# A change to a kernel

A Trainium2 kernel in raw Bass. Each change is traced through the code before it is run; then its result is given, and at the end why.

## The inputs

From the reference program:

~~~python
D_MODEL = 1024
BATCH = 1
SEQ = 512
DEPTH = 1
DEC_BATCH = 8
DEC_SEQ = 1
PAST_LEN = 4096
PAGE_SIZE = 128
N_META = 16
RWKV_WIDTH = D_MODEL // 2
RWKV_HEAD_DIM = 64
RWKV_HEADS = RWKV_WIDTH // RWKV_HEAD_DIM
DECAY_LORA = 64
AAA_LORA = 64
GATE_LORA = 128
SHIFT_WIDTH = 3 * RWKV_WIDTH + DECAY_LORA + AAA_LORA + GATE_LORA
LNX_EPS = 64e-5
RET_WIDTH = D_MODEL // 2
RET_HEADS = 4
RET_KEY_DIM = RET_WIDTH // RET_HEADS
RET_VAL_DIM = RET_WIDTH // RET_HEADS
RET_CHUNK = 128
ROPE_BASE = 10000.0
IN_WIDTH = SHIFT_WIDTH + 4 * RET_WIDTH + 2 * D_MODEL
N_GROUPS = 4
EXPERTS_PER_GROUP = 4
N_EXPERTS = N_GROUPS * EXPERTS_PER_GROUP
TOP_K = 2
EXPERT_FF = 256
RMS_EPS = 1e-6
kernel_name = "rwkv7_retention_hier_moe_step"
F32 = jnp.float32
_drawn_inputs = setup_inputs
def setup_inputs(seed: int = 0) -> dict:
    key = jax.random.key(seed)
    ks = jax.random.split(key, 40)
    n = lambda i, shape, s: jax.random.normal(ks[i], shape, F32) * s
    L = DEPTH
    return {
        'x_prompt': n(0, (BATCH, SEQ, D_MODEL), 1.0),
        'x_sample': n(1, (DEC_BATCH, DEC_SEQ, D_MODEL), 1.0),
        'state_wkv': n(2, (L, DEC_BATCH, RWKV_HEADS, RWKV_HEAD_DIM, RWKV_HEAD_DIM), 1.0),
        'state_shift': n(3, (L, DEC_BATCH, SHIFT_WIDTH), 1.0),
        'state_ret': n(4, (L, DEC_BATCH, RET_HEADS, RET_KEY_DIM, RET_VAL_DIM), 0.5),
        'meta_tokens': n(5, (N_META, D_MODEL), 1.0),
        'norm1_g': 1.0 + n(6, (L, D_MODEL), 0.05),
        'w_in': n(7, (L, D_MODEL, IN_WIDTH), D_MODEL ** -0.5),
        'shift_mu': jax.random.uniform(ks[8], (L, SHIFT_WIDTH), F32),
        'decay_w0': jax.random.uniform(ks[9], (L, RWKV_WIDTH), F32, -6.0, 1.0),
        'decay_up': n(10, (L, DECAY_LORA, RWKV_WIDTH), 0.1),
        'aaa_a0': n(11, (L, RWKV_WIDTH), 0.1),
        'aaa_up': n(12, (L, AAA_LORA, RWKV_WIDTH), 0.5 * AAA_LORA ** -0.5),
        'gate_up': n(13, (L, GATE_LORA, RWKV_WIDTH), GATE_LORA ** -0.5),
        'k_k': 0.85 + n(14, (L, RWKV_WIDTH), 0.05),
        'k_a': 1.0 + n(15, (L, RWKV_WIDTH), 0.05),
        'r_k': n(16, (L, RWKV_HEADS, RWKV_HEAD_DIM), 0.1),
        'lnx_w': 1.0 + n(17, (L, RWKV_WIDTH), 0.05),
        'lnx_b': n(18, (L, RWKV_WIDTH), 0.01),
        'w_branch_a': n(19, (L, RWKV_WIDTH, D_MODEL), RWKV_WIDTH ** -0.5),
        'w_branch_b': n(20, (L, RET_WIDTH, D_MODEL), RET_WIDTH ** -0.5),
        'w_out': n(21, (L, D_MODEL, D_MODEL), D_MODEL ** -0.5),
        'norm2_g': 1.0 + n(22, (L, D_MODEL), 0.05),
        'router_group_w': n(23, (L, D_MODEL, N_GROUPS), D_MODEL ** -0.5),
        'router_group_b': n(24, (L, N_GROUPS), 0.01),
        'router_expert_w': n(25, (L, D_MODEL, N_EXPERTS), D_MODEL ** -0.5),
        'router_expert_b': n(26, (L, N_EXPERTS), 0.01),
        'expert_w_gate': n(27, (L, N_EXPERTS, D_MODEL, EXPERT_FF), D_MODEL ** -0.5),
        'expert_w_up': n(28, (L, N_EXPERTS, D_MODEL, EXPERT_FF), D_MODEL ** -0.5),
        'expert_w_down': n(29, (L, N_EXPERTS, EXPERT_FF, D_MODEL), EXPERT_FF ** -0.5),
        'final_norm_g': 1.0 + n(30, (D_MODEL,), 0.05),
    }
def setup_inputs(seed=0):
    import zlib
    import numpy as np
    out = dict(_drawn_inputs(seed))
    spreads = {}
    factors = {'lnx_b': 5.41, 'router_group_b': 7.312, 'router_expert_b': 8.0}
    for name, (base, spread) in spreads.items():
        noise = np.random.default_rng([zlib.crc32(name.encode()), seed]).standard_normal(out[name].shape)
        drawn = base * np.exp(spread * noise) if base else spread * noise
        out[name] = jnp.asarray(drawn.astype(out[name].dtype))
    for name, factor in factors.items():
        out[name] = (out[name] * factor).astype(out[name].dtype)
    return out
~~~

## The kernel

This version passes the check below. Parts that the changes do not touch are left out, as marked.

~~~python
import math
from contextlib import ExitStack
import numpy as np
import concourse.bass as bass
from concourse import mybir
F32 = mybir.dt.float32
I32 = mybir.dt.int32
BF16 = mybir.dt.bfloat16
ALU = mybir.AluOpType
ACT = mybir.ActivationFunctionType
AX = mybir.AxisListType
P = 128
D = 1024
KD = D // P
META, SEQ, NB = 16, 512, 8
TP = META + SEQ
T = TP + NB
HT = T // 2
PAST = 4096
NP = 4
RH = 4
C = 64
CHUNKS = [(c * C, min(C, TP - c * C)) for c in range((TP + C - 1) // C)]
# ... lines 24 to 40 left out
LATE = 3
SHIFT_TILES = 14
RET0, GA0, GB0 = 14, 30, 38
# ... lines 44 to 48 left out
_n = 0
# ... lines 50 to 55 left out
_n = 0
# ... lines 57 to 112 left out
for _h in range(RH):
    for _r in range(2):
        _js = [j for j in range(TT) if j * P < RS[_r + 1]]
# ... lines 116 to 127 stand in the diff
VAR = [(0, NP, 0, HT), (NP, NP + 2, HT, SEQ), (6, 7, SEQ, T)]
HEADS = (12, 22, 32, 42)
# ... lines 130 to 136 left out
def order():
    def proj(m):
        return [("j_proj", m, 0), ("j_proj", m, 1)]
    def seven(n, after):
        out = []
        for i in range(SEVEN):
            out.append(("j_w", n, i))
            if i in BEHIND:
# ... lines 145 to 150 stand in the diff
    def then(b, *steps):
        behind.setdefault(b, []).extend(steps)
    at_k = [0, 2, 3, 5, 6, 8, 9, 10, 12]
    for h, b in enumerate(HEADS):
# ... lines 155 to 169 left out
    for h, at in enumerate(ORN):
        for hf in range(2):
# ... lines 172 to 175 left out
    for hf in range(2):
# ... lines 177 to 201 left out
        for hf in range(2):
# ... lines 203 to 210 left out
    for n in range(NRP, len(PAIRS)):
        after = {i: behind.get(SEVEN * (n - NRP) + i, []) for i in range(SEVEN)}
        after[6] = [("shift", PAIRS[n][0])] + after[6]
        if n > NRP:
            after[0] = [("shift", PAIRS[n - 1][1])] + after[0]
# ... lines 216 to 235 stand in the diff
            out.append(side.pop(0))
            made[0] = now[0]
            n -= 1
        return out
# ... lines 240 to 256 stand in the diff
        if c < 0:
            return [], [], [], [], []
# ... lines 259 to 261 left out
    bonus = []
# ... lines 263 to 265 left out
    def norms(g):
        n0, n1, _, _ = VAR[g]
        out = [("j_var", g)] + [("ln_r", g, i) for i in range(2 if g < 2 else 1)]
        for n in range(n0, n1):
            p0, p1, _, _ = UNITS[n]
# ... lines 271 to 276 stand in the diff
        r, sa, y, sb, st = solved(c)
# ... lines 278 to 285 stand in the diff
        s += ([("wk_e", c + 2)] if c + 2 < len(CHUNKS) else []) + take(2, 1)
        s += [("wk_x", c + 1, 4)] + y + take(1)
        s += [("wk_t", c + 1, 4)] + sb + prep(c + 2, ("wk_p", 0)) + take(2, 1)
        s += [("wk_x", c + 1, 8)] + st + prep(c + 2, ("wk_p", 1)) + take(2, 1)
# ... lines 290 to 297 stand in the diff
            side += norms(1)
        s += [("wk_t", c + 1, 8)] + prep(c + 2, ("wk_d", 0)) + take(1)
# ... lines 300 to 302 left out
    r, sa, _, _, st = solved(len(CHUNKS) - 1)
# ... lines 304 to 331 left out
    s += [("j_rst", h) for h in range(RH)]
    return s
STEPS = order()
# ... lines 335 to 350 stand in the diff
def hybrid_step(nc, I, O):
    with ExitStack() as ctx:
        E = ctx.enter_context
        sem_names = set()
        def sem(name):
            assert name not in sem_names
            sem_names.add(name)
            return E(nc.semaphore(name))
        NARENA = 51840
        arena = E(nc.sbuf_tensor("arena", [P, NARENA], F32))
        top = [0]
        def at(n, *dims, start=None):
            if start is None:
                start = top[0]
                top[0] += n
            assert start + n <= NARENA, (start, n)
            a = arena[:, start:start + n]
            if len(dims) == 2:
                return a.rearrange("p (a b) -> p a b", a=dims[0])
            if len(dims) == 3:
                return a.rearrange("p (a b c) -> p a b c", a=dims[0], b=dims[1])
            if len(dims) == 4:
                return a.rearrange("p (a b c d) -> p a b c d", a=dims[0], b=dims[1], c=dims[2])
            return a
# ... lines 375 to 383 left out
        wt = at(NW * 1024, NW, 8, P)
        ret_o = at(RH * T, RH, T)
        tmp = at(4 * T, 4, T)
        base = top[0]
        con1 = at(NCON - NKEEP)
        ret = at(16 * T, 16, T)
# ... lines 390 to 399 left out
        r_f = at(NP * T, NP, T)
        k_f = at(NP * T, NP, T)
# ... lines 402 to 406 left out
        b_f = at(NP * T, NP, T)
        kk_f = at(NP * T, NP, T)
# ... lines 409 to 426 left out
        st = at(2 * NP * C, 2, NP, C)
        stp = at(NP * C, NP, C)
        w_ba = [at(2048, KD // 2, NP, P, start=x) for x in (base - 4 * T - RH * T, raw0)]
# ... lines 430 to 435 left out
        mg0 = top[0]
        merged = at(KD * T, KD, T)
        sga = at(KD * T, KD, T)
        raws = [at(2 * (T + 1), 2, T + 1, start=x) for x in (mg0 + KD * T, raw0 - NP * T)]
        rot = at(T, start=mg0 + KD * T)
        k0, h0 = slice(0, KD // 2), KD // 2 * HT
        t1n, t2n, t4 = [at(h0, KD // 2, HT, start=mg0 + KD * T + 2 * (T + 1) + i * h0) for i in range(3)]
        top[0] = max(top[0], mg0 + KD * T + 2 * (T + 1) + 3 * h0)
        s4 = at(512, KD // 2, P, start=top1)
        t3 = at(h0, KD // 2, HT, start=top1 + 512)
        assert top1 + 512 + h0 <= smp0 - 2048
        SLOTS_AT = [u_end, mg0 + KD * T - 3072]
# ... lines 448 to 451 left out
        sh = at(SHIFT_TILES * 9, SHIFT_TILES, 9)
        eps = at(1)
        lnx_eps = at(1)
# ... lines 455 to 462 stand in the diff
            return kv[0:rows, h, 1, t0 * P:t1 * P].rearrange("p (t v) -> p t v", v=P)
        def halves(n):
            o = SLOTS_AT[(n + 1) % 2]
            a, b, s1, s2 = [at(w, w // P, P, start=o + x) for x, w in ((0, 1024), (1024, 1024), (2048, 512), (2560, 512))]
# ... lines 467 to 487 left out
        s_w = [sem(f"s_w{i}") for i in range(NW)]
        s_wp = [sem(f"s_wp{i}") for i in range(2)]
        s_sum = {i: sem(f"s_sum{i}") for i in range(2) if (len(ON_POOL) if i else len(ON_POOL) < len(PAIRS))}
        s_asm = sem("s_asm")
        s_job = sem("s_job")
# ... lines 493 to 498 left out
        s_u = sem("s_u")
        s_raw = sem("s_raw")
# ... lines 501 to 507 stand in the diff
        s_roq = sem("s_roq")
        s_od = sem("s_od")
        s_osq = sem("s_osq")
        s_on = sem("s_on")
# ... lines 512 to 520 left out
        s_ab = sem("s_ab")
# ... lines 522 to 549 left out
        def job_done(eng, step):
            eng.wait_ge(s_job, JOBS[step] + 1)
        def job_read(eng, step):
            b, n = SLOT[step]
            eng.wait_ge(s_free[b], n + 1)
        def job_ps(step, n=HT, rows=P):
            return bank(SLOT[step][0], n, rows)
        def cols(hf):
            return slice(hf * HT, (hf + 1) * HT)
        quarter = {"b11": u[:, 0:KD // 2, cols(0)], "b12": u[:, 0:KD // 2, cols(1)],
                   "b21": u[:, KD // 2:KD, cols(0)], "b22": u[:, KD // 2:KD, cols(1)]}
        def summed_up(eng, n, k):
            on = int(n in ON_POOL)
            eng.wait_ge(s_sum[on], 4 * len([x for x in range(n) if (x in ON_POOL) == on]) + k + 1)
        def pair_sum(n, k):
            a, b, s1, s2 = halves(n)
            lo, hi = slice(0, KD // 2), slice(KD // 2, KD)
            return [(s1, b[:, lo], b[:, hi]), (s2, s1, a[:, lo]), (b[:, lo], b[:, lo], a[:, lo]), (s4, a[:, hi], s2)][k]
        def sum_ready(eng, n, k):
            if k == 0:
# ... lines 570 to 575 stand in the diff
                    eng.wait_ge(s_asm, 3 * n + 3)
                elif m == ab_[1]:
                    eng.wait_ge(s_asm, 3 * n + 2)
                    job_read(eng, ("j_w", n, 6))
# ... lines 580 to 582 left out
        def made(n, side, hf):
# ... lines 584 to 679 left out
        fs = E(nc.sbuf_tensor("fs", [P, TT + LATE + 1], F32))
# ... lines 681 to 855 left out
        def at_first(eng, s_, per, n):
            eng.wait_ge(s_, n)
# ... lines 858 to 860 left out
        def _(sp):
            def half_of_x(hf):
                for k in range(0, KD, 2):
                    sp.dma_start(u[:, k:k + 2, cols(hf)], I["x"][:, k:k + 2, cols(hf)]).then_inc(s_x[hf][k // 2], 16)
            half_of_x(0)
            half_of_x(1)
            sp.dma_start(con[:, 0:NFIRST], I["con"][:, 0:NFIRST]).then_inc(s_load, 16)
            sp.dma_start(vec, I["vec"]).then_inc(s_load, 16)
            def tables():
# ... lines 870 to 886 stand in the diff
                elif n == 1:
                    job_done(sp, ("j_proj", RET0 + RH, 1))
                else:
                    job_done(sp, ("j_w", n - 2, 6))
                for i in range(2):
                    sp.dma_start(halves(n)[i], I["w_in"][PAIRS[n][i]]).then_inc(s_wp[n % 2], 16)
            def turned(j):
                n = ROPES.index(j)
                if n:
# ... lines 896 to 902 stand in the diff
                sp.wait_ge(s_vb, h + 1)
                sp.dma_start(kv_dram[h, :, :, :], kv[:, h, :, 0:(TT - 1) * P]).then_inc(s_out, 16)
                sp.dma_start(kvt_dram[h, :, :, :], kv[0:LASTT, h, :, (TT - 1) * P:TT * P]).then_inc(s_out, 16)
            for i in range(2):
                sp.dma_start(wt[:, i], I["w_in"][RET0 + RH * i]).then_inc(s_w[i], 16)
            tables()
            pair(0)
            sp.dma_start(s_new, I["rets0"]).then_inc(s_rets, 16)
# ... lines 911 to 932 left out
            pair(8)
            sp.wait_ge(s_ph, 1)
# ... lines 935 to 945 stand in the diff
            sp.dma_start(O["wkvp"], st[:, NCH % 2]).then_inc(s_out, 16)
            sp.wait_ge(s_raw, 2 * SHIFT_TILES)
            sp.dma_start(O["shift"], sh).then_inc(s_out, 16)
# ... lines 949 to 960 stand in the diff
            sp.wait_ge(s_out, 16 * (4 + 2 * RH))
            for hf in range(2):
                job_read(sp, ("j_ba", 7, hf))
            sp.dma_start(g_row, I["gfrow"]).then_inc(d_ld, 16)
# ... lines 965 to 990 left out
        def _(pool):
            sums = 0
            for n in sorted(ON_POOL):
                for k in range(4):
                    sum_ready(pool, n, k)
                    nc.gpsimd.tensor_tensor(*pair_sum(n, k), ALU.add).then_inc(s_sum[1], 1)
                    sums += 1
                    pool.wait_ge(s_sum[1], sums)
# ... lines 999 to 1002 left out
        def _(pe):
            mm = nc.tensor.matmul
            def open_job(step):
                b, n = SLOT[step]
# ... lines 1007 to 1032 stand in the diff
                a, b, s1, s2 = halves(n)
                lo, hi = slice(0, KD // 2), slice(KD // 2, KD)
                if i == 0:
                    pe.wait_ge(s_wp[n % 2], 32 * (n // 2 + 1))
                if i in (2, 4, 5):
                    summed_up(pe, n, {2: 1, 4: 2, 5: 3}[i])
                if n == 0 and i in (2, 4, 6):
                    pe.wait_ge(s_u, 2 * KD + {2: 2, 4: 3, 6: 4}[i])
                w, x = [(a[:, lo], quarter["b11"]), (a[:, hi], quarter["b21"]), (s2, t2n), (s1, t1n), (b[:, lo], t3),
                        (s4, quarter["b22"]), (b[:, hi], t4)][i]
                for k in range(KD // 2):
                    last = mm(ps, w[:, k, :], x[:, k, :], start=(k == 0 and i in (0, 1, 3)), stop=(k == KD // 2 - 1),
                              skip_group_check=i not in (0, 1, 3))
                last.then_inc(s_job, 1)
            def positions(i):
                pe.wait_ge(d_sel, i + 1)
                for t in range(EARLY) if i == 0 else range(EARLY, TT + 1):
                    o = bank(6)[:, PS0 + NE * t:PS0 + NE * t + NE]
                    for q in range(min(t, TT - 1) + 1 if t < TT else TT):
                        last = mm(o, trib[:, :] if q == t else oneb[:, :], selb[:, q, :], start=(q == 0),
# ... lines 1053 to 1059 stand in the diff
                    ps = open_job(step)
                    for k in range(KD):
                        pe.wait_ge(s_sq if k % 2 == 0 else s_sqa, KD // 2 * step[2] + k // 2 + 1)
                        last = mm(ps, ones, merged[:, k, cols(step[2])], start=(k == 0), stop=(k == KD - 1))
                    last.then_inc(s_job, 1)
# ... lines 1065 to 1076 stand in the diff
                    if kind == "j_vt":
                        tile_made(pe, RET0 + 8 + h)
                    else:
                        pe.wait_ge(s_kq, ROPES.index(RH + h) + 1)
# ... lines 1081 to 1090 left out
                    last.then_inc(s_job, 1)
# ... lines 1092 to 1101 left out
                elif kind == "rs_b":
                    h = step[1]
                    pe.wait_ge(s_sn, h + 1)
                    pe.wait_ge(s_kq, ROPES.index(h) + 1)
# ... lines 1106 to 1109 left out
                elif kind == "j_ros":
# ... lines 1111 to 1113 left out
                    mm(job_ps(step, NB), o_smp[:, h, :], cc("fold"), start=True, stop=True).then_inc(s_job, 1)
                elif kind == "j_score":
# ... lines 1116 to 1118 left out
                    pe.wait_ge(s_kq, ROPES.index(RH + h) + 1)
                    mm(job_ps(step, i1 - i0, n), ret[:, 4 + h, j * P:j * P + n], ret[:, h, i0:i1],
                       start=True, stop=True).then_inc(s_job, 1)
# ... lines 1122 to 1134 left out
                elif kind == "j_orms":
                    ps = open_job(step)
                    pe.wait_ge(s_osq, step[1] + 1)
                    mm(ps, ones, tmp[:, step[1], cols(step[2])], start=True, stop=True).then_inc(s_job, 1)
                elif kind == "j_lora":
                    _, k, p, hf = step
                    ps = open_job(step)
# ... lines 1142 to 1144 left out
                    mm(ps, w[rows, p * P:(p + 1) * P], x[rows, cols(hf)], start=True, stop=True)\
                        .then_inc(s_job, 1)
                elif kind == "j_kks":
                    hf = step[1]
                    ps = open_job(step)
# ... lines 1150 to 1153 left out
                    last.then_inc(s_job, 1)
                elif kind == "j_kkb":
                    _, p, hf = step
                    ps = open_job(step)
# ... lines 1158 to 1162 left out
                    last.then_inc(s_job, 1)
                elif kind == "j_bon":
                    _, p, hf = step
                    ps = open_job(step)
                    pe.wait_ge(s_bont, p + 1)
# ... lines 1168 to 1174 stand in the diff
                    q = c % 2
                    pe.wait_ge(s_ab, c + 1)
# ... lines 1177 to 1186 left out
                    for i in range(2):
                        for p in range(NP):
                            for s in range(2):
                                _, _, full, part = wk(c, s)
# ... lines 1191 to 1203 left out
                    if c == 0:
                        pe.wait_ge(s_shift, SHIFT_TILES)
# ... lines 1206 to 1246 left out
                elif kind == "wk_r":
# ... lines 1248 to 1254 left out
                    for p in range(NP):
                        for s in range(2):
                            _, w, full, part = wk(c, s)
                            mm(psum[part, 3072 + 64 * p:3072 + 64 * p + 64], ar[full, q, p, 0, 0:w], st[full, q, p, :],
                               start=True, stop=False)
                        for s in range(2):
                            _, w, full, part = wk(c, s)
# ... lines 1262 to 1358 left out
                elif kind in ("j_ba", "j_out"):
# ... lines 1360 to 1362 left out
                    if kind == "j_ba":
                        pe.wait_ge(s_wp[m // 4], 16 * (len(PAIRS) + 1))
# ... lines 1365 to 1370 left out
                    last.then_inc(s_job, 1)
# ... lines 1372 to 1415 left out
                elif kind in ("ranked", "route"):
# ... lines 1417 to 1427 left out
                    def final_state(h):
# ... lines 1429 to 1432 left out
                        last.then_inc(s_job, 1)
# ... lines 1434 to 1448 left out
        def _(act):
# ... lines 1450 to 1457 left out
            def f(out, in_, fn=ACT.Copy, s=None, **kw):
                run(nc.scalar.activation(out, in_, fn, **kw), s)
            act.wait_ge(s_set, 2)
            f(dummy, eps, ACT.Sqrt)
            for step in STEPS:
                kind = step[0]
                free = s_free[SLOT[step][0]] if step in SLOT else None
# ... lines 1465 to 1468 left out
                if kind == "j_norm":
                    if step[2] == 0:
                        act.wait_ge(s_load, 32)
                    job_done(act, step)
                    f(tmp[:, 0, cols(step[2])], job_ps(step), ACT.Sqrt, scale=1.0 / D, bias=eps, s=free)
# ... lines 1474 to 1485 stand in the diff
                        act.wait_ge(s_asm, 3 * n - 3 + {0: 1, 2: 3, 3: 2}[i])
                    if n >= NRP and i == 1:
# ... lines 1488 to 1491 left out
                        else:
                            act.wait_ge(s_shift, 2 * (n - NRP) - 2)
# ... lines 1494 to 1496 left out
                elif kind == "shift":
                    m = step[1]
                    n, side = shift_at(m)
                    act.wait_ge(s_asm, 3 * n + (2 if side else 3))
# ... lines 1501 to 1534 left out
                elif kind == "lora_in":
                    act.wait_ge(s_load2, 80)
                    act.wait_ge(s_shift, 2)
                    f(wad[0:64, :], wad[0:64, :], ACT.Tanh, s=s_lin)
                    f(gd, gd, ACT.Sigmoid, s=s_lin)
                elif kind == "j_lora":
                    _, k, p, hf = step
                    job_done(act, step)
                    if (k, p, hf) == ("w", 0, 0):
                        act.wait_ge(s_on, RH)
# ... lines 1545 to 1552 left out
                elif kind == "wk_e":
# ... lines 1554 to 1558 left out
                    else:
                        act.wait_ge(s_ab, c)
# ... lines 1561 to 1566 left out
                elif kind in ("wk_a", "wk_k"):
# ... lines 1568 to 1570 left out
                    for i in (0, 1) if kind == "wk_a" else (2,):
                        act.wait_ge(s_px, 3 * c + i + 1)
                        for s in range(2):
# ... lines 1574 to 1576 left out
                            nc.scalar.activation(tok[c % 2][part, i, :, :], src, ACT.Copy).then_inc(s_toks if s else s_act, 1)
# ... lines 1578 to 1650 left out
        def _(dve):
# ... lines 1652 to 1663 left out
            def tt(out, a, b, op=ALU.mult, s=None):
                run(v.tensor_tensor(out, a, b, op), s)
# ... lines 1666 to 1673 left out
            for step in STEPS:
                kind = step[0]
                free = s_free[SLOT[step][0]] if step in SLOT else None
# ... lines 1677 to 1690 left out
                elif kind == "tk":
# ... lines 1692 to 1698 left out
                    else:
                        stt(t4, t2n, -1.0, q["b21"], ALU.mult, ALU.subtract, s=s_u)
                elif kind == "ws" and step[1] not in ON_POOL:
# ... lines 1702 to 1707 stand in the diff
                    job_read(dve, ("j_w", n, (0, 3, 2)[k]))
                    if k == 0 and n >= NRP + 2:
# ... lines 1710 to 1712 left out
                elif kind == "shift":
                    m = step[1]
                    n, side = shift_at(m)
                    dve.wait_ge(s_raw, 2 * SHIFT_ORDER.index(m) + 2)
# ... lines 1717 to 1719 left out
                elif kind == "gmul":
                    h = step[1]
                    dve.wait_ge(s_sig, h + 1)
                    tt(gsg[:, h, :], gsg[:, h, :], ret[:, 12 + h, :], s=s_on)
                elif kind == "gout":
                    h = step[1]
                    tt(ret_o[:, h, :], ret_o[:, h, :], gsg[:, h, :], s=s_on)
                elif kind == "rope":
# ... lines 1728 to 1734 stand in the diff
                    tt(x, tmp[:, 2, :], tmp[:, 3, :], ALU.add, s=s_kq)
                elif kind == "j_kt":
# ... lines 1737 to 1780 left out
                elif kind == "phase2":
                    dve.wait_ge(s_out, 16 * (1 + 2 * RH))
                    dve.wait_ge(s_att, len(RB))
                    ts(kept_mu, vec[:, VEC["mu"]:VEC["mu"] + SHIFT_TILES], -1.0, 1.0, ALU.mult, ALU.add)
                    for x in raws:
                        run(v.memset(x[:, :, 0:1], 0.0), s_ph if x is raws[1] else None)
# ... lines 1787 to 1792 stand in the diff
                    hf = step[2]
                    job_read(dve, ("j_orms", h, hf))
                    run(v.reciprocal(tmp[:, h, cols(hf)], tmp[:, h, cols(hf)]))
# ... lines 1796 to 1875 left out
                elif kind == "wk_t":
# ... lines 1877 to 1882 left out
                    ps = bank(5, 256).rearrange("t (a p k) -> t a p k", a=2, p=NP)
# ... lines 1884 to 1893 left out
                elif kind == "wk_s":
                    c = step[1]
                    q = c % 2
                    dve.wait_ge(s_ps, 2 * c + 1)
# ... lines 1898 to 1904 stand in the diff
                    p = step[1]
                    def tok_bc(a):
                        return bc(a[:, p, TP:T], 64)
                    w_, a1, a2 = ws[:, p], t1, t2
# ... lines 1909 to 1930 left out
                    else:
                        ps = job_ps(step, 512).rearrange("k (b v) -> k b v", b=NB)
# ... lines 1933 to 1975 left out
                elif kind == "j_ba":
                    _, m, hf = step
# ... lines 1978 to 1984 stand in the diff
                    tt(merged[:, m, cols(hf)], merged[:, m, cols(hf)], sga[:, m, cols(hf)], ALU.add, s=s_mg)
                elif kind == "j_out":
# ... lines 1987 to 2054 left out
        with nc.Fori(0, rounds) as r:
            def at_least(eng, s, per, n):
                assert n > 0
                eng.wait_ge(s, r * per + n)
# ... lines 2059 to 2293 left out
                    def tt(out, x, y, op, s):
                        v.tensor_tensor(out, x, y, op).then_inc(s, 1)
# ... lines 2296 to 2418 left out
    out["w_in"] = tiles(x["w_in"][0])
    out["w_bb"] = tiles(x["w_branch_b"][0])
    out["w_ba"] = tiles(x["w_branch_a"][0])
# ... lines 2422 to 2454 left out
~~~

## The check

Each version is built for the chip and then run in the instruction-level simulator with its race detector on. The run must end, and the outputs must be finite and agree with the reference within bounds. A version can fail by a data race, a semaphore race, a deadlock, NaN or inf, wrong values, a read of memory that it has not written, or a refusal by the build. The simulator fills memory that was never written with NaN and refuses most reads of bytes that still belong to an earlier tile. The race detector takes semaphore waits and drains, with what follows from them, as order. Queue order serves between TensorE's matmuls and transposes, except in the row-tile case below; on another engine it does not order a compute instruction's write after an earlier compute instruction's read, whatever the distance. It also counts as data races, when nothing orders them, two engines on one PSUM bank and 32-partition quadrant, reads included; two matmuls from different row tiles of one tiling mode into one bank and quadrant; and two Pool instructions in which different Q7 cores both read or both write the same 16 partitions, the cores being counted from each operand's start partition. A wait on an engine's compute instruction covers its earlier compute instructions. Most reads of SBUF or PSUM bytes last written under another tensor's name are refused, padding included.

## Change 1, to the kernel above

~~~diff
--- before.py
+++ after.py
@@ -116,12 +116,21 @@
         for _j in _js:
             RB.append((_h, _r, _j, max(RS[_r], _j * P), RS[_r + 1], _j == _js[0], _j == _js[-1]))
 NB_H = len(RB) // RH
-PARTS = {"j_proj": 4, "j_bb": 2}
+PARTS = {"j_f": 2, "j_bb": 2}
 PAIRS = [(RET0 + 8, RET0 + 1), (RET0 + 5, RET0 + 9), (RET0 + 2, RET0 + 6), (RET0 + 10, RET0 + 3),
          (RET0 + 7, RET0 + 11), (RET0 + 12, RET0 + 13), (RET0 + 14, RET0 + 15),
          (12, 13), (4, 5), (6, 7), (0, 1), (2, 3), (8, 9), (10, 11)]
 NRP = 7
 SEVEN = 7
+FILL = [(GB0 + 2 * j, GB0 + 2 * j + 1) for j in range(4)] + [(GA0 + 2 * j, GA0 + 2 * j + 1) for j in range(4)]
+GROUPS = [("f", 0), ("f", 1), ("f", 2), ("f", 3), ("b", 0), ("b", 1), ("b", 2), ("b", 3), ("b", 4), ("b", 5), ("f", 4),
+          ("f", 5), ("b", 6), ("f", 6), ("b", 7), ("f", 7)]
+WITH = {(1, 0): [("fs", 0)], (1, 1): [("fs", 1)], (3, 0): [("fs", 2), ("th", 0)], (4, 1): [("fs", 3)], (6, 0): [("th", 1)],
+        (6, 1): [("th", 2)]}
+FREE_AT = (0, 2, 6)
+ADDED = {1: 0, 4: 3, 5: 2}
+SPOT = [(0, 0), (0, 0), (0, 1), (1, 1), (1, 1), (0, 1), (1, 0)]
+LATE_PART = [(0, 0), (1, 1), (0, 1)]
 BEHIND = {1: 0, 4: 1, 5: 2}
 ON_POOL = set()
 UNITS = [(p, p + 1, 0, HT) for p in range(NP)] + [(0, 2, HT, SEQ), (2, 4, HT, SEQ), (0, NP, SEQ, T)]
@@ -145,6 +154,8 @@
                 out.append(("wa", n, BEHIND[i]))
             if n + 1 < len(PAIRS):
                 out += [("ws", n + 1, k) for k in {3: [0], 4: [1], 5: [2], 6: [3]}.get(i, [])]
+            else:
+                out += [("fs", 0, k) for k in {3: [0], 4: [1], 5: [2]}.get(i, [])]
             out += after.get(i, [])
         return out
     behind = {}
@@ -216,20 +227,20 @@
         s += seven(n, after)
     s += [("shift", PAIRS[-1][1]), ("st0",)]
     fill = []
-    def parts(st, n):
-        return [("pre", st, i) for i in range(n - 1)] + [st]
-    for m in range(8):
-        for st in proj(GB0 + m):
-            fill += parts(st, PARTS["j_proj"])
-        for hf in range(2):
-            fill += parts(("j_bb", m, hf), PARTS["j_bb"])
-    for m in range(8):
-        for st in proj(GA0 + m):
-            fill += parts(st, PARTS["j_proj"])
+    for kind, n in GROUPS:
+        if kind == "f":
+            for i in range(SEVEN):
+                for part, st in enumerate([("pre", ("j_f", n, i), 0), ("j_f", n, i)]):
+                    fill.append(([(k, n, x) for k, x in WITH.get((i, part), []) if n or k == "th" or x == 3], st, part == 0 and i in FREE_AT))
+        else:
+            for hf in range(2):
+                fill += [([], ("pre", ("j_bb", n, hf), 0), True), ([], ("j_bb", n, hf), False)]
     side = []
     now, made = [0], [-9]
     def whole_job():
-        return not fill or fill[0][0] == "pre" and fill[0][2] == 0
+        return not fill or fill[0][2]
+    def between():
+        return not fill or fill[0][1][1][2] == 0
     def beside(n=1):
         out = []
         while side and n and not side[0][0].startswith("j_"):
@@ -240,17 +251,17 @@
     def take(n, b=0):
         out = []
         for _ in range(n):
-            if whole_job() and bonus and not (side and side[0][0].startswith("j_")):
-                out += [bonus.pop(0), bonus.pop(0)]
-            elif whole_job() and side and side[0][0].startswith("j_") and now[0] - made[0] >= 2:
+            if whole_job() and side and side[0][0].startswith("j_") and now[0] - made[0] >= 2:
                 out.append(side.pop(0))
-                if side and side[0][0] == "j_mean":
-                    out.append(side.pop(0))
+            elif whole_job() and bonus:
+                for _ in range(min(len(bonus), 2 if between() else 1)):
+                    out.append(bonus.pop(0))
             elif b:
                 out += beside()
                 b -= 1
             if fill:
-                out.append(fill.pop(0))
+                with_it, st, _ = fill.pop(0)
+                out += with_it + [st]
             now[0] += 1
         return out
     def solved(c):
@@ -271,6 +282,7 @@
             out += [("j_bc", n)] if g < 2 else [("ln_w", n, p0)]
             out += [("ln_b", n, p) for p in range(p0, p1 if g < 2 else 1)] + [("ln_g", n)]
         return out
+    bonus += [("j_bon", p, hf) for p in range(NP) for hf in range(2)]
     s += take(6)
     for c in range(-1, len(CHUNKS) - 1):
         w = CHUNKS[c + 1][1]
@@ -278,8 +290,6 @@
         if c == 5:
             side += [("j_mean", n) for n in range(NP)]
         lev = [b for b in LEVELS[1:] if b < w]
-        if c == -1:
-            bonus += [("j_bon", p, hf) for p in range(NP) for hf in range(2)]
         s += [("wk_a", c + 1)] + take(3, 1)
         s += [("wk_x", c + 1, 2)] + r + take(2, 1)
         s += [("wk_t", c + 1, 2), ("wk_k", c + 1)] + sa + ([("wk_sp", c)] if c >= 0 else [])
@@ -290,8 +300,9 @@
         if c == 5:
             while not whole_job():
                 s += take(1)
-            assert not side, side
-            s += [("j_var", 0)]
+            assert all(k == "j_mean" for k, _ in side), side
+            s += side + [("j_var", 0)]
+            side[:] = []
             side += norms(0)[1:]
         if c == len(CHUNKS) - 2:
             side[0:0] = [("j_mean", 4), ("j_mean", 5)]
@@ -335,16 +346,25 @@
 JOBS = {s: n for n, s in enumerate([s for s in STEPS if s[0].startswith("j_")])}
 SMALL = ("j_vt", "j_kt", "j_t4", "j_ros", "j_score", "j_orms", "j_lora", "j_kks", "j_kkb")
 SLOT = {}
-for _k, _b0 in ((False, 0), (True, 4)):
-    for _n, _s in enumerate([s for s in JOBS if (s[0] in SMALL) == _k and s[0] != "j_rst"]):
-        SLOT[_s] = (_b0 + _n % 2, _n // 2)
+for _n, _s in enumerate([s for s in JOBS if s[0] in SMALL]):
+    SLOT[_s] = (4 + _n % 2, _n // 2)
+_last, _open, _used = 1, None, [0, 0]
+for _s in [s for s in JOBS if s[0] not in SMALL and s[0] != "j_rst"]:
+    if _s[0] == "j_f":
+        if _s[2] == 0:
+            _open = 1 - _last
+        _b = (_open + _s[2]) % 2
+        if _s[2] == SEVEN - 1:
+            _open = None
+    else:
+        _b = 1 - (_last if _open is None else _open)
+    SLOT[_s] = (_b, _used[_b])
+    _used[_b] += 1
+    _last = _b
+assert [s[1] for s in STEPS if s[0] == "j_bb"] == sorted(s[1] for s in STEPS if s[0] == "j_bb")
+assert STEPS.index(("j_bb", 7, 1)) < STEPS.index(("j_mean", NP))
+TANH = {s[1:]: n for n, s in enumerate([s for s in STEPS if s[0] == "th"])}
 ROPES = [s[1] for s in STEPS if s[0] == "rope"]
-KINDS = {"j_proj": "in", "j_bb": "bb"}
-WTILES = []
-for _s in STEPS:
-    if (_s[0] == "j_bb" or _s[0] == "j_proj" and _s[1] >= GA0) and _s[2] == 0:
-        WTILES.append((_s[0], _s[1], (0, 1)))
-WIDX = {(k, m, h): n for n, (k, m, hs) in enumerate(WTILES) for h in hs}
 NW = 3
 def bank_of(step):
     return SLOT[step][0]
@@ -455,8 +475,20 @@
         dummy = at(1)
         shs = at(SHIFT_TILES * NB, SHIFT_TILES, NB, start=smp0)
         kept_mu = at(SHIFT_TILES, start=smp0 + SHIFT_TILES * NB)
-        def fill_tile(i):
-            return at(1024, KD, P, start=SLOTS_AT[1] + 1024 * i) if i < NW else wt[:, i % NW]
+        t3f = at(h0, KD // 2, HT, start=mg0 + KD * T)
+        moved = [x[:, :, 0:HT] for x in (r_f, k_f, b_f, kk_f)]
+        assert h0 <= 2 * (T + 1)
+        def bb_tile(m):
+            o = HT + P * (m % 2)
+            return tmp[:, :, o:o + P]
+        def fill_in(j):
+            o = SLOTS_AT[0 if j else 1]
+            return [at(w, w // P, P, start=o + x) for x, w in ((0, 1024), (1024, 1024), (2048, 512), (2560, 512))]
+        def fill_t(j):
+            return [t1n, t2n, t3f, t4] if j < 4 else moved
+        def fill_out(j, side, hf):
+            m = FILL[j][side]
+            return merged[:, m - GB0, cols(hf)] if m >= GB0 else sga[:, m - GA0, cols(hf)]
         def k_tok(h, t0, t1, rows=P):
             return kv[0:rows, h, 0, t0 * P:t1 * P].rearrange("p (t v) -> p t v", v=P)
         def v_tok(h, t0, t1, rows=P):
@@ -501,7 +533,7 @@
         s_shift = sem("s_shift")
         s_sig = sem("s_sig")
         s_kq = sem("s_kq")
-        s_rot = sem("s_rot")
+        s_copy = sem("s_copy")
         s_vb = sem("s_vb")
         s_rsp = sem("s_rsp")
         s_sn = sem("s_sn")
@@ -570,6 +602,24 @@
                 eng.wait_ge(s_wp[n % 2], 32 * (n // 2 + 1))
             if k == 3 and n:
                 job_done(eng, ("j_w", n - 1, 5))
+        def fill_sum(j, k):
+            a, b, s1, s2 = fill_in(j)
+            lo, hi = slice(0, KD // 2), slice(KD // 2, KD)
+            return [(s1, b[:, lo], b[:, hi]), (s2, s1, a[:, lo]), (b[:, lo], b[:, lo], a[:, lo]), (s1, a[:, hi], s2)][k]
+        def fill_summed(eng, j, k):
+            eng.wait_ge(s_sum[0], 4 * len(PAIRS) + 4 * j + k + 1)
+        def fill_loaded(eng, j, i):
+            if j:
+                eng.wait_ge(s_w[i], 16 * (j + 1))
+            else:
+                eng.wait_ge(s_w[2], 32)
+        def gate_made(eng, m, hf):
+            j = [m in ab_ for ab_ in FILL].index(True)
+            spot = (FILL[j].index(m), hf)
+            if spot in LATE_PART:
+                eng.wait_ge(s_sig, RH + TANH[(j, LATE_PART.index(spot))] + 1)
+            else:
+                job_read(eng, ("j_f", j, SEVEN - 1))
         def tile_made(eng, m):
             for n, ab_ in enumerate(PAIRS):
                 if m == ab_[0]:
@@ -870,17 +920,6 @@
                 for dst, src in ((con[:, NFIRST + P:NKEEP], I["con"][:, NFIRST + P:NKEEP]), (con1, I["con"][:, NKEEP:NCON]), (shs, I["sh0"]), (up_wa, I["up_wa"]),
                                  (up_g, I["up_g"])):
                     sp.dma_start(dst, src).then_inc(s_load2, 16)
-            def weights(i):
-                kind, m, _ = WTILES[i]
-                if i >= NW:
-                    if i < 2 * NW:
-                        job_done(sp, ("j_w", len(PAIRS) - 1, 6))
-                    k0, m0, h0 = WTILES[i - NW]
-                    job_done(sp, (k0, m0, h0[0 if i < 2 * NW else -1]))
-                else:
-                    job_done(sp, ("j_w", len(PAIRS) - 2, 6))
-                nk = KD if kind == "j_proj" else NP
-                sp.dma_start(fill_tile(i)[:, 0:nk, :], I["w_" + KINDS[kind]][m]).then_inc(s_w[i % NW], 16)
             def pair(n):
                 if n == 0:
                     job_done(sp, ("j_norm", 0, 1))
@@ -896,7 +935,7 @@
                     sp.wait_ge(s_kq, n)
                 tile_made(sp, RET0 + j)
                 for i in range(2):
-                    sp.dma_start(rot[i::2], ret[1 - i::2, j, :]).then_inc(s_rot, 16)
+                    sp.dma_start(rot[i::2], ret[1 - i::2, j, :]).then_inc(s_copy, 16)
             def kept(h):
                 for k in ("j_vt", "j_kt", "j_t4"):
                     job_read(sp, (k, h))
@@ -935,11 +974,39 @@
             sp.dma_start(ws, I["wkv0"]).then_inc(s_rets, 16)
             for n in range(9, len(PAIRS)):
                 pair(n)
-            for i in range(len(WTILES)):
-                weights(i)
-                if i == WIDX[("j_bb", 7, 0)] + NW:
-                    job_done(sp, ("j_bb", 7, 1))
-                    sp.dma_start(w_ba[0], I["w_ba"][0:4].rearrange("m p k c -> p m k c")).then_inc(s_wp[0], 16)
+            def fill_weights(j, i):
+                if j >= 2 and i == 0:
+                    fill_summed(sp, j - 1, 3)
+                elif j >= 2:
+                    job_done(sp, ("j_f", j - 1, SEVEN - 1))
+                sp.dma_start(fill_in(j)[i], I["w_in"][FILL[j][i]]).then_inc(s_w[i if j else 2], 16)
+            def branch_weights(m):
+                job_done(sp, ("j_bb", m - 2, 1) if m >= 2 else ("j_bon", NP - 1, 1))
+                sp.dma_start(bb_tile(m), I["w_bb"][m]).then_inc(s_w[2], 16)
+            job_done(sp, ("j_w", len(PAIRS) - 2, SEVEN - 1))
+            for i in range(2):
+                fill_weights(0, i)
+            sp.wait_ge(s_shift, SHIFT_TILES - 2)
+            sp.dma_start(t3f, t3).then_inc(s_copy, 16)
+            job_done(sp, ("j_w", len(PAIRS) - 1, SEVEN - 1))
+            for i in range(2):
+                fill_weights(1, i)
+            for kind, n in GROUPS[1:]:
+                if kind == "b":
+                    if n + 2 < 8:
+                        branch_weights(n + 2)
+                    if n == 3:
+                        sp.wait_ge(s_ab, 5)
+                        for x, y in zip(moved, fill_t(0)):
+                            sp.dma_start(x, y).then_inc(s_copy, 16)
+                elif n + 1 < len(FILL):
+                    for i in range(2):
+                        fill_weights(n + 1, i)
+                    if n == 2:
+                        for m in range(2):
+                            branch_weights(m)
+            job_done(sp, ("j_bb", 7, 1))
+            sp.dma_start(w_ba[0], I["w_ba"][0:4].rearrange("m p k c -> p m k c")).then_inc(s_wp[0], 16)
             sp.wait_ge(s_st, NCH + 1)
             sp.wait_ge(s_ps, 2 * NCH)
             sp.dma_start(w_ba[1], I["w_ba"][4:8].rearrange("m p k c -> p m k c")).then_inc(s_wp[1], 16)
@@ -949,12 +1016,12 @@
             sp.wait_ge(s_ws, NP)
             sp.dma_start(O["wkvs"], ws).then_inc(s_out, 16)
             sp.wait_ge(s_ys, NP)
+            for i in (SEVEN - 2, SEVEN - 1):
+                job_done(sp, ("j_f", len(FILL) - 1, i))
             for i in range(2):
                 m = slice(4 * i, 4 * i + 4)
                 sp.dma_start(w_out[:, m], I["w_out"][m].rearrange("m p k c -> p m k c")).then_inc(s_wo[i], 16)
                 if i == 0:
-                    for q in range(2):
-                        job_done(sp, ("j_proj", GA0 + 7, q))
                     sp.dma_start(u, I["x"]).then_inc(s_x[0][0], 16)
                     for dst, src in ((wr[:, :, 0:20], I["w_r"]), (bias, I["b_r"])):
                         sp.dma_start(dst, src).then_inc(d_ld, 16)
@@ -1007,26 +1074,49 @@
                 if n:
                     pe.wait_ge(s_free[b], n)
                 return job_ps(step)
-            def products(step, nk, rhs, part=None):
-                kind, m, hf = step
-                np_ = PARTS.get(kind)
+            def first_pair(step):
+                _, m, hf = step
+                ps = open_job(step)
+                i = (m - RET0) // RH
+                if hf == 0:
+                    pe.wait_ge(s_w[i], 16)
+                for k in range(KD):
+                    if i == 0:
+                        pe.wait_ge(s_u, KD * hf + k + 1)
+                    last = mm(ps, wt[:, i, k, :], u[:, k, cols(hf)], start=(k == 0), stop=(k == KD - 1))
+                last.then_inc(s_job, 1)
+            def branch(step, part):
+                _, m, hf = step
                 ps = job_ps(step) if part else open_job(step)
-                if m in (RET0, RET0 + RH) and kind == "j_proj":
-                    i = (m - RET0) // RH
-                    if hf == 0:
-                        pe.wait_ge(s_w[i], 16)
-                    for k in range(nk):
-                        if i == 0:
-                            pe.wait_ge(s_u, KD * hf + k + 1)
-                        last = mm(ps, wt[:, i, k, :], rhs[:, k, cols(hf)], start=(k == 0), stop=(k == nk - 1))
+                if part == 0 and hf == 0:
+                    if m == 0:
+                        pe.wait_ge(s_on, 2 * RH)
+                    pe.wait_ge(s_w[2], 32 + 32 * (m // 2 + 1))
+                for k in range(part * NP // 2, (part + 1) * NP // 2):
+                    last = mm(ps, bb_tile(m)[:, k, :], ret_o[:, k, cols(hf)], start=(k == 0), stop=(k == NP - 1))
+                if part:
                     last.then_inc(s_job, 1)
-                    return
-                i = WIDX[step]
-                if hf == WTILES[i][2][0] and not part:
-                    pe.wait_ge(s_w[i % NW], 16 * (i // NW + 1 + (i % NW < 2)))
-                for k in range(nk) if part is None else range(part * nk // np_, (part + 1) * nk // np_):
-                    last = mm(ps, fill_tile(i)[:, k, :], rhs[:, k, cols(hf)], start=(k == 0), stop=(k == nk - 1))
-                if part is None or part == np_ - 1:
+            def fill_part(step, part):
+                _, j, i = step
+                ps = job_ps(step) if part else open_job(step)
+                a, b, s1, s2 = fill_in(j)
+                m1n, m2n, m3, m4 = fill_t(j)
+                lo, hi = slice(0, KD // 2), slice(KD // 2, KD)
+                if part == 0:
+                    if i in (0, 6):
+                        fill_loaded(pe, j, i // 6)
+                    elif i >= 2:
+                        fill_summed(pe, j, {2: 1, 3: 0, 4: 2, 5: 3}[i])
+                    if j == 0 and i == 4:
+                        pe.wait_ge(s_copy, 16 * (4 * RH + 1))
+                    if j == 4 and i == 2:
+                        pe.wait_ge(s_copy, 16 * (4 * RH + 5))
+                w, x = [(a[:, lo], quarter["b11"]), (a[:, hi], quarter["b21"]), (s2, m2n), (s1, m1n), (b[:, lo], m3),
+                        (s1, quarter["b22"]), (b[:, hi], m4)][i]
+                for k in range(2 * part, 2 * part + 2):
+                    last = mm(ps, w[:, k, :], x[:, k, :], start=(k == 0 and i in (0, 1, 3)), stop=(k == KD // 2 - 1),
+                              skip_group_check=i not in (0, 1, 3))
+                if part:
                     last.then_inc(s_job, 1)
             def one_of_seven(n, i):
                 ps = open_job(("j_w", n, i))
@@ -1053,7 +1143,6 @@
                                   stop=(q == min(t, TT - 1)))
                 last.then_inc(d_pos, 1)
             pe.wait_ge(s_set, 1)
-            halved = [s_[1] for s_ in STEPS if s_[0] == "pre"]
             for step in STEPS:
                 kind = step[0]
                 if kind == "j_norm":
@@ -1065,12 +1154,15 @@
                 elif kind == "j_w":
                     one_of_seven(step[1], step[2])
                 elif kind == "j_proj":
-                    products(step, KD, u, PARTS[kind] - 1 if step in halved else None)
+                    first_pair(step)
                 elif kind == "pre":
-                    if step[1] == ("j_bb", 0, 0):
-                        pe.wait_ge(s_on, 2 * RH)
                     _, whole_step, part = step
-                    products(whole_step, *((KD, u) if whole_step[0] == "j_proj" else (NP, ret_o)), part)
+                    if whole_step[0] == "j_f":
+                        fill_part(whole_step, part)
+                    else:
+                        branch(whole_step, part)
+                elif kind == "j_f":
+                    fill_part(step, 1)
                 elif kind in ("j_vt", "j_kt", "j_t4"):
                     h = step[1]
                     ps = open_job(step)
@@ -1168,7 +1260,7 @@
                     mm(ps, bones, tmp[:, p, cols(hf)],
                        start=True, stop=True).then_inc(s_job, 1)
                 elif kind == "j_bb":
-                    products(step, NP, ret_o, PARTS[kind] - 1)
+                    branch(step, 1)
                 elif kind == "wk_a":
                     c = step[1]
                     t0, w, _, _ = wk(c, 0)
@@ -1474,12 +1566,22 @@
                 elif kind == "j_proj":
                     _, m, hf = step
                     job_done(act, step)
-                    if m < GA0:
-                        f(ret[:, m - RET0, cols(hf)], job_ps(step), s=free)
-                    elif m < GB0:
-                        f(sga[:, m - GA0, cols(hf)], job_ps(step), ACT.Tanh, scale=0.5, s=free)
+                    f(ret[:, m - RET0, cols(hf)], job_ps(step), s=free)
+                elif kind == "j_f" and step[2] not in ADDED:
+                    _, j, i = step
+                    if j == 0 and i == 0:
+                        act.wait_ge(s_asm, 3 * len(PAIRS))
+                    job_done(act, step)
+                    x = fill_out(j, *SPOT[i])
+                    if i == SEVEN - 1:
+                        f(x, job_ps(step), ACT.Tanh, scale=-0.5, s=free)
                     else:
-                        f(merged[:, m - GB0, cols(hf)], job_ps(step), ACT.Tanh, scale=0.5, s=free)
+                        f(x, job_ps(step), s=free, scale=-1.0 if i == 3 else 1.0)
+                elif kind == "th":
+                    _, j, k = step
+                    job_read(act, ("j_f", j, (1, 4, 5)[k]))
+                    x = fill_out(j, *LATE_PART[k])
+                    f(x, x, ACT.Tanh, scale=0.5, s=s_sig)
                 elif kind == "j_w":
                     _, n, i = step
                     if n and i in (0, 2, 3):
@@ -1702,6 +1804,23 @@
                     _, n, k = step
                     sum_ready(dve, n, k)
                     tt(*pair_sum(n, k), ALU.add, s=s_sum[0])
+                elif kind == "j_f" and step[2] in ADDED:
+                    _, j, i = step
+                    job_read(dve, ("j_f", j, ADDED[i]))
+                    job_done(dve, step)
+                    x = fill_out(j, *SPOT[i])
+                    tt(x, x, job_ps(step), ALU.subtract if i == 4 else ALU.add, s=free)
+                elif kind == "fs":
+                    _, j, k = step
+                    if k == 0:
+                        fill_loaded(dve, j, 1)
+                        if j >= 2:
+                            job_done(dve, ("j_f", j - 1, 5))
+                    elif k == 1:
+                        fill_loaded(dve, j, 0)
+                    elif k == 3:
+                        job_done(dve, ("j_f", j, 3))
+                    tt(*fill_sum(j, k), ALU.add, s=s_sum[0])
                 elif kind == "wa":
                     _, n, k = step
                     job_read(dve, ("j_w", n, (1, 4, 5)[k]))
@@ -1728,7 +1847,7 @@
                     j = step[1]
                     a = 1.0 if j < RH else P ** -0.5
                     dve.wait_ge(s_load2, 80)
-                    dve.wait_ge(s_rot, 32 * (ROPES.index(j) + 1))
+                    dve.wait_ge(s_copy, 32 * (ROPES.index(j) + 1))
                     x = ret[:, j, :]
                     stt(tmp[:, 2, :], rot, a, cc("sin"), ALU.mult, ALU.mult)
                     stt(tmp[:, 3, :], x, a, cc("cos"), ALU.mult, ALU.mult)
@@ -1787,6 +1906,7 @@
                     run(v.memset(ep[:, :, :, 0:1], 1.0))
                     run(v.memset(psum[:, 3328:3584], 0.0))
                 elif kind == "st0":
+                    dve.wait_ge(s_copy, 16 * (4 * RH + 1))
                     run(v.memset(st[:, 0], 0.0), s_st)
                 elif kind == "orn":
                     h = step[1]
@@ -1898,7 +2018,7 @@
                     tt(st[:, 1 - q], bank(7, 256).rearrange("t (p k) -> t p k", p=NP), stp, ALU.add, s=s_st)
                 elif kind == "j_bb":
                     _, m, hf = step
-                    job_read(dve, ("j_proj", GB0 + m, hf))
+                    gate_made(dve, GB0 + m, hf)
                     job_done(dve, step)
                     stt(merged[:, m, cols(hf)], merged[:, m, cols(hf)], 1.0, job_ps(step), ALU.add, ALU.mult, s=free)
                 elif kind in ("sm_a", "j_sk", "sm_b", "j_sv", "sm_c", "sm_y", "j_sy", "sm_d"):
@@ -1978,7 +2098,7 @@
                     job_done(dve, step)
                     if hf == 0:
                         for q in range(2):
-                            job_read(dve, ("j_proj", GA0 + m, q))
+                            gate_made(dve, GA0 + m, q)
                             job_read(dve, ("j_bb", m, q))
                     stt(sga[:, m, cols(hf)], sga[:, m, cols(hf)], 1.0, job_ps(step), ALU.add, ALU.mult, s=free)
                     job_read(dve, step)
~~~

### Trace

1. Hunks in order.
 - Tables: `FILL`, `GROUPS`, `WITH`, `SPOT`, `LATE_PART`. The gate projections become eight seven-product pairs `j_f`, with sums `fs` and late tanh `th`.
 - `seven` adds `("fs", 0, 0..2)`. The fill list and `take` change, and `bonus` is filled earlier.
 - c == 5 flushes the remaining `j_mean`.
 - `SLOT`: big jobs get an open bank per group.
 - Buffers: `t3f` and `moved`, `bb_tile` in `tmp`, `fill_in`, `fill_t`, `fill_out`. `s_rot` is renamed `s_copy`.
 - Helpers: `fill_sum`, `fill_summed`, `fill_loaded`, `gate_made`.
 - SP: the weights loop is replaced, and copies into `t3f` and `moved` are added.
 - PE: `first_pair`, `branch`, `fill_part`.
 - ACT and DVE: `j_f`, `th`, `fs`. `st0` gains a wait. `j_bb` and `j_ba` use `gate_made`.

2. Is the algebra right? Take a as tile one and A1 = -a. Bank X gets i = 0, 2, 4, 6 and bank Y gets 1, then 3 and 5.
 - Spot (0,0) = a_lo·b11 + a_hi·b21, from i=0 copied and i=1 added.
 - After i=2, X = -U2, copied to (0,1). At i=5, Y = -P5-P3 is added, which gives tile one's second half.
 - At i=3, Y = -P5, copied with scale -1. At i=4, X = -U3 is subtracted, giving P5+U3.
 - At i=6, X = -C21, and `scale=-0.5` corrects the sign.
 The late tanh steps follow jobs 1, 4 and 5. The signs agree given `stt(t4, t2n, -1.0, q["b21"], ...)`; the other `tk` lines are left out.

3. Can another job destroy an open bank? `_b = (_open + _s[2]) % 2` keeps X for even i. Other big jobs take `1 - _open`, which is Y. Y must survive from i=3 to i=5, and `FREE_AT = (0, 2, 6)` admits a job only before i = 0, 2 and 6. At those points Y holds nothing still needed. `open_job` waits on `s_free[b]`, so ACT's read of X ends before the next accumulation.

4. Semaphore counts.
 - `s_w[2]`: fill 0 gives 32, then branch tiles 16 each. m=0 waits 64, m=2 waits 96, m=6 waits 160 = 32 + 8·16.
 - `s_w[0]` and `s_w[1]`: 16 from the first tiles, then 32 at j=1 and 144 at j=7, equal to 16(j+1) after its load.
 - `s_copy`: eight ropes at 32 give 256, `t3f` makes 272 = 16·17, four more make 336 = 16·21. Both written thresholds match.
 - `s_sum[0]`: 56 from the pairs (14·4), then fs(0,0) is 57.

5. Reuse of one `fill_in` slot for j ≥ 1. Loading `a` waits `fill_summed(sp, j - 1, 3)`. fs 3 itself waits for job 3, so PE's i=0 and i=1 and the earlier sums are past. Loading `b` waits for job 6. fs 0 overwriting s1 waits `job_done(dve, ("j_f", j - 1, 5))`; fs 3 overwriting s1 waits for job 3. For j = 0 and 1 the loads wait for pairs 12 and 13 respectively. These close.

6. Does SP deadlock? Its loop order is loads 2, 3, branch tiles 0 and 1, load 4, tiles 2 to 5, then `sp.wait_ge(s_ab, 5)`, the four copies, tiles 6 and 7, and later loads. PE's b4 and b5 need tiles 4 and 5, already issued. PE first needs the copies at fill entry 56 + 24 + 4 = 84. At about a dozen takes per chunk that lies well after chunk 4's preparation; some takes are left out, so this is a fair estimate only.

7. `t3f` starts at `mg0 + KD*T`, over `rot` and `raws[0]`. Its DMA follows `s_shift` ≥ 12. The line choosing the raw buffer per pair is left out; if it is n % 2, pair 12 is the last user of `raws[0]`. The old `t3` bytes are held until the copy by `st0`'s wait for 272.

8. Which bytes do j ≥ 4 outputs take? `FILL[4]` = (30, 31), so `fill_out(4, 0, 0)` is `sga[:, 0, 0:268]`. `sga` is allocated directly after `merged`, so it begins at `mg0 + KD*T`. This is exactly where `t3f` begins: `at(h0, ..., start=mg0 + KD * T)` with h0 = 4·268 = 1072. Hence the first 268 floats of `t3f` are the spot (0,0) of group 4. t1n, t2n and t4 lie further inside `sga`, from offset 1074.

9. Who reads those bytes last? PE does for j < 4; ACT's `job_done` on (4,0) covers PE's earlier instructions, so that read is ordered. The other reader is SP: `for x, y in zip(moved, fill_t(0)): sp.dma_start(x, y).then_inc(s_copy, 16)`. The third copy reads all of `t3f`.

10. What holds ACT's first write until that copy ends? For `("j_f", 4, 0)` ACT runs `job_done(act, step)` then `f(x, job_ps(step), ...)`. PE's (4,0) waits `fill_loaded(pe, 4, 0)`, i.e. `s_w[0]` ≥ 80, and the bank's `s_free`. That weight load is issued in SP's f3 iteration, before the copies. The copy wait is only `if j == 4 and i == 2: pe.wait_ge(s_copy, 16 * (4 * RH + 5))`, one product too late for this write. DVE's i=1 update of the same spot has `job_read` of i=0 and `job_done` of i=1, no copy wait either.

11. Could another path order it? A wait on the copy's own completion, or a chain from it, could. `s_copy` is waited by ropes (up to 256), `st0` and PE j=0 (272), and PE at (4,2) (336). None reaches 336 before (4,0). Branch tiles 6 and 7 are issued after the copies, but b6 follows f4, and the Trainium skill's DMA page says that DMAs of one queue are not ordered in completion. The semaphore alone gives that order. The ACT write to `sga[:, 0, 0:268]` and the DMA read of `t3f` are therefore unordered.

12. Remaining places. `bb_tile` covers columns 268 to 523 of `tmp`, inside 536, and its first load follows the last `j_bon`; later users of `tmp` are left out. Destinations of `moved` end at column 267, within chunk 4 (256 to 319), matching `s_ab` ≥ 5, though the `s_ab` increment is unseen. `gate_made` uses `s_sig` RH+1 onward, consistent with RH sigmoid increments.

13. Forecast: no earlier build or counting fault shows. The write-after-read on `t3f` by group 4's first output lacks order on every schedule, so the detector should report a data race. A lucky timing would still leave it unordered.

Verdict before the run: it fails with a data race (chance of passing: 6 in 100).

### Result

The version failed with a data race.

~~~text
RaceCondition: Single-core race (core 0)
WRITE(arena) without proper synchronization with prior op READ(arena) that updates s_copy to 320, but this WRITE only waited on s_copy >= 272. The prior op is SDMA packets on HWDGE queue of SP (qSPDynamicHW) engines 0,1,2,3,4,5,6,7,8,9,10,11,12,13,14,15 (#91 on engine 0).
Prior Instruction I-212 :  SP DMACopy out=[dt.float32@arena_set+21925:[[51840, 128], [536, 4], [1, 268]]] in=[dt.float32@arena_set+47173:[[51840, 128], [268, 4], [1, 268]]] queue=qSPDynamicHW mode=Copy oob_is_err=True cce_op=AluOpType.bypass single_packet=False ant_dge_precooked=False  update:S[s_copy]+=16
Current Instruction I-6024 : ACT Activation wait:S[s_job]>=248 out=[dt.float32@arena_set+47173:[[51840, 128], [1, 268]]] in=[dt.float32@psum_set+512:[[4096, 128], [1, 268]], 0, 1, 0] func=ActivationFunctionType.Copy  update:S[s_free1]++1
~~~

## Trying a fix

Step 10 already found this: the third copy, raising `s_copy` to 320, reads the `t3f` bytes at 47173 that ACT's `("j_f", 4, 0)` overwrites knowing only 272. PE's wait for 336 must precede product 0, so `job_done` carries it to ACT and DVE.

~~~diff
--- before.py
+++ after.py
@@ -1110,5 +1110,5 @@
                     if j == 0 and i == 4:
                         pe.wait_ge(s_copy, 16 * (4 * RH + 1))
-                    if j == 4 and i == 2:
+                    if j == 4 and i == 0:
                         pe.wait_ge(s_copy, 16 * (4 * RH + 5))
                 w, x = [(a[:, lo], quarter["b11"]), (a[:, hi], quarter["b21"]), (s2, m2n), (s1, m1n), (b[:, lo], m3),
~~~

ACT's first write waits for PE's job (4,0), which now follows all four copies; later writes over `t1n`, `t2n` and `t4`, and reads of `moved`, inherit that order. The wait moves from fill entry 84 to 80. About 13 printed takes per chunk still leave it after chunk 4's preparation, so deadlock is unlikely. Later users of `tmp` or the weight slots could hide another fault. Chance of passing: 77 in 100.

The patched version passed the check.

The run confirms that holding PE's product 0 of group 4 until all four copies are complete closes the race, and that the earlier wait does not deadlock; the patched version was not run on a chip. It cures the fault, and the change stands whole. Given up is the overlap of products 0 and 1 of group 4, and of PE work queued behind them, with unfinished copies. The word "must" in the try is too strong: a wait for 336 in ACT before its `("j_f", 4, 0)` write, which DVE's `job_read` follows, would order the same accesses, with PE's wait kept for its reads of `moved`. The forecast's worry over later `tmp` users rested on left-out lines.

## Why change 1 failed

The deciding rule is on the Trainium skill's DMA page: only a DMA's full completion increment shows that it is done. An engine that overwrites the source of such a copy must be ordered after the copy's read, and here a wait for that increment, direct or through a chain, gives this. Before the change no such copies existed, and PE read `u` directly for these projections, so the `job_done` before the write to `sga` was enough. A chip has the same gap: an early write would spoil `m3` for groups 4 to 7. Whether timing ever allows it is not run.

The trace in hindsight. The forecast was right. Steps 8 to 11 decided it and name the exact pair in the message. Two false counts: step 4, "and 144 at j=7", is 128 (16 for the first tile, then seven loads of 16). Step 10, "one product too late", is two: the wait sat before product 2, while the write follows product 0. The message settles step 11: ACT knew 272 at most. Step 11's "The semaphore alone gives that order" is too strict: within one ring a later packet's write comes after an earlier packet's read. Nothing before (4,0) waits for a DMA issued after the copies, so its conclusion holds. Step 8 puts all of `t4` inside `sga`, but its last two floats lie past the end (1074 + 3·1072 = 4290, against 4288); this changes nothing. Step 6's takes per chunk, step 7's raw-buffer choice and step 12's `s_ab` increment rested on left-out lines.

To carry over. When a DMA reads a buffer that is then reused, check that every writer of the old bytes, and not only the first reader of the new copy, is ordered after the DMA's read; for an engine this is usually a wait for the DMA's full completion count, direct or through a chain.
